# A change to a kernel

A Trainium2 kernel in Tile. Each change is traced through the code before it is run; then its result is given, and at the end why.

## The inputs

From the reference program:

~~~python
D_MODEL = 2048
BATCH = 1
SEQ = 512
DEPTH = 1
GLA_HEADS = 4
GLA_DK = 128
GLA_DV = 256
GLA_RANK = 16
GLA_TAU = 16.0
GLA_CHUNK = 64
DIFF_HEADS = 4
DIFF_DQK = 128
DIFF_DV = 2 * DIFF_DQK
Q_BLOCK = 128
D_FF = 5632
CONV_W = 3
EPS = 1e-6
GLA_QK = GLA_HEADS * GLA_DK
GLA_V = GLA_HEADS * GLA_DV
DIFF_QK = DIFF_HEADS * 2 * DIFF_DQK
DIFF_V = DIFF_HEADS * DIFF_DV
MIX_WIDTH = GLA_V + DIFF_V
IN_SPLITS = (GLA_QK, GLA_QK, GLA_V, GLA_V, GLA_RANK, DIFF_QK, DIFF_QK, DIFF_V)
IN_COLS = sum(IN_SPLITS)
kernel_name = 'hybrid_gla_diffattn_convffn'
_drawn_inputs = setup_inputs
def setup_inputs(seed: int = 0) -> dict:
    key = jax.random.key(seed)
    ks = jax.random.split(key, 20)
    nrm = lambda k, shape: jax.random.normal(k, shape, jnp.float32)
    gain = lambda k, n: 1.0 + 0.1 * nrm(k, (DEPTH, n))
    return {
        'x': nrm(ks[0], (BATCH, SEQ, D_MODEL)),
        'attn_pre_norm': gain(ks[1], D_MODEL),
        'w_in': nrm(ks[2], (DEPTH, D_MODEL, IN_COLS)) * D_MODEL ** -0.5,
        'w_alpha_up': nrm(ks[3], (DEPTH, GLA_RANK, GLA_QK)) * GLA_RANK ** -0.5,
        'b_alpha': 0.1 * nrm(ks[4], (DEPTH, GLA_QK)),
        'gla_norm': gain(ks[5], GLA_DV),
        'lambda_q1': 0.1 * nrm(ks[6], (DEPTH, DIFF_DQK)),
        'lambda_k1': 0.1 * nrm(ks[7], (DEPTH, DIFF_DQK)),
        'lambda_q2': 0.1 * nrm(ks[8], (DEPTH, DIFF_DQK)),
        'lambda_k2': 0.1 * nrm(ks[9], (DEPTH, DIFF_DQK)),
        'diff_norm': gain(ks[10], DIFF_DV),
        'w_o': nrm(ks[11], (DEPTH, MIX_WIDTH, D_MODEL)) * MIX_WIDTH ** -0.5,
        'attn_post_norm': gain(ks[12], D_MODEL),
        'ffn_pre_norm': gain(ks[13], D_MODEL),
        'w_ffn_in': nrm(ks[14], (DEPTH, D_MODEL, 2 * D_FF)) * D_MODEL ** -0.5,
        'conv_w': nrm(ks[15], (DEPTH, CONV_W, D_FF)) * CONV_W ** -0.5,
        'conv_b': 0.02 * nrm(ks[16], (DEPTH, D_FF)),
        'w_ffn_out': nrm(ks[17], (DEPTH, D_FF, D_MODEL)) * D_FF ** -0.5,
        'ffn_post_norm': gain(ks[18], D_MODEL),
    }
def setup_inputs(seed=0):
    import zlib
    import numpy as np
    out = dict(_drawn_inputs(seed))
    spreads = {}
    factors = {'conv_b': 4.942}
    for name, (base, spread) in spreads.items():
        noise = np.random.default_rng([zlib.crc32(name.encode()), seed]).standard_normal(out[name].shape)
        drawn = base * np.exp(spread * noise) if base else spread * noise
        out[name] = __import__('jax').numpy.asarray(drawn.astype(out[name].dtype))
    for name, factor in factors.items():
        out[name] = (out[name] * factor).astype(out[name].dtype)
    return out
~~~

## The kernel

This version passes the check below. Parts that the changes do not touch are left out, as marked.

~~~python
import math
from contextlib import ExitStack
import concourse.bass as bass
import concourse.tile as tile
from concourse import mybir
from concourse.masks import make_identity
from concourse._compat import with_exitstack
F32 = mybir.dt.float32
F32R = mybir.dt.float32r
U8 = mybir.dt.uint8
AF = mybir.ActivationFunctionType
ALU = mybir.AluOpType
AX = mybir.AxisListType
PSUM = bass.MemoryType.PSUM
P = 128
D = 2048
S = 512
NT = S // P
KT = D // P
EPS = 1e-6
GH, GDK, GDV, RANK = 4, 128, 256, 16
TAU = 16.0
DH, DQK, DDV = 4, 128, 256
DFF = 5632
NF = DFF // P
LAMBDA_INIT = 0.8 - 0.6 * math.exp(0.0)
# ... lines 27 to 32 stand in the diff
                 attn_post_norm, ffn_pre_norm, w_ffn_in, conv_w, conv_b, w_ffn_out,
                 ffn_post_norm, out):
    nc = tc.nc
    x2, out2 = x[0], out[0]
    w_in3 = w_in[0].rearrange("(k p) c -> p k c", p=P)
# ... lines 38 to 40 left out
    def dma(o, i):
        return nc.sync.dma_start(out=o, in_=i)
# ... lines 43 to 45 left out
    tt = nc.vector.tensor_tensor
    ts = nc.vector.tensor_scalar
    stt = nc.vector.scalar_tensor_tensor
    mm = nc.tensor.matmul
    small = ctx.enter_context(tc.tile_pool(name="small", bufs=8))
    const = ctx.enter_context(tc.tile_pool(name="const", bufs=1))
    psm = ctx.enter_context(tc.tile_pool(name="psm", bufs=4, space=PSUM))
    psa = ctx.enter_context(tc.tile_pool(name="psa", bufs=4, space=PSUM))
    wpool = ctx.enter_context(tc.tile_pool(name="w", bufs=6))
    ident = const.tile([P, P + 72], F32, name="ident")[:, :P]
# ... lines 56 to 59 left out
    cols = const.tile([P, 4 + 4 * NF], F32, name="cols")
    ah = const.tile([P, NT, KT, P], F32R, name="ah")
    al = const.tile([P, NT, KT, P], F32R, name="al")
    def bank(pool=None):
        return (pool or psa).tile([P, 512], F32, name="bank", tag="bank")
    SHIFT = {0: 0, 64: 16, -64: 112}
    small_pools = []
    side = [64]
    def narrow_place():
        side[0] = -side[0]
        return side[0]
    fill = []
    pace = [0.0, 0.0]
# ... lines 73 to 82 left out
    def drain():
        while fill:
            for _ in fill.pop(0):
                pass
    def load(src, a):
        raw = wpool.tile([P, GR], F32, name="raw", tag="raw", bufs=4)
        dma(raw.rearrange("p (a b) -> p a b", a=a), src)
        return raw
    def granule(src, a, raw=None, spare=None, place=0):
        if raw is None:
            raw = load(src, a)
        if spare in small_pools:
            hi, lo = (spare.tile([P, GR], F32R, name=v, tag="split") for v in ("whi", "wlo"))
        else:
            o = SHIFT[place]
            hi, lo = ((spare or wpool).tile([P, GR + 128], F32R, name=v, tag="split")[:, o:o + GR]
                      for v in ("whi", "wlo"))
        act(hi, raw, AF.Copy)
        tt(lo, raw, hi.bitcast(F32), ALU.subtract)
        r = "p (a b) -> p a b"
        return hi.rearrange(r, a=a), lo.rearrange(r, a=a)
# ... lines 104 to 109 left out
    def split(hi, lo, src):
        act(hi, src, AF.Copy)
        tt(lo, src, hi.bitcast(F32), ALU.subtract)
    def transpose_into_act(src, t, slot0, n):
        for g in range(0, n, 4):
            m = min(4, n - g)
            b = bank()
            for j in range(m):
                nc.tensor.transpose(b[:, j * P:(j + 1) * P], src[:, (g + j) * P:(g + j + 1) * P], ident)
            bv = b[:, :m * P].rearrange("p (k c) -> p k c", k=m)
# ... lines 120 to 141 stand in the diff
    def mm_n(banks, t, g, w):
        for k in range(2):
            s = 2 * g + k
            st, sp = s == 0, s == KT - 1
# ... lines 146 to 148 left out
    def proj_n(w3, col, emit, order=tuple(range(KT)), first=0, banks=None):
        if banks is None:
            banks = [bank(psm) for _ in range(NT)]
        for g in range(first, KT // 2):
            w = granule(w3[:, order[2 * g]:order[2 * g] + 2, col:col + 512], 2)
            for t in range(NT):
                mm_n(banks, t, g, w)
# ... lines 156 to 175 stand in the diff
        rs, raws, w = {}, {}, {}
        banks = [bank(psm) for _ in range(NT)]
        col = C_GV + 512 * c
        def load_x(t):
            for i in range(2):
                dma(xts[t][:, H2[i]], x2[t * P:(t + 1) * P, H2[i]])
        def load_w(*gs):
# ... lines 183 to 189 stand in the diff
                act(jb, xts[t][:, H2[i]], AF.Square, accum_out=ss[:, i:i + 1])
            sm = small.tile([P, 1], F32, name="ss", tag="ss")
            nc.gpsimd.tensor_tensor(sm, ss[:, 0:1], ss[:, 1:2], ALU.add)
            rs[t] = rsqrt_mean(sm, D)
        def scale(t, *ps):
            for i in ps:
                stt(xts[t][:, H4[i]], xts[t][:, H4[i]], rs[t], gb[:, H4[i]], ALU.mult, ALU.mult)
        def turn(t, *ps):
            for i in ps:
                transpose_into_act(xts[t][:, H4[i]], t, 4 * i, 4)
        def prods(t, *gs):
            for g in gs:
                mm_n(banks, t, g, w[g])
# ... lines 203 to 241 left out
        scale(3, 2, 3)
        prods(3, 2)
        turn(3, 2, 3)
        prods(3, 3)
# ... lines 246 to 260 stand in the diff
        nc.vector.memset(m, 1.0)
        nc.gpsimd.affine_select(m, m, [[-2 * hs, nb], [0, hs]], ALU.is_ge, 0.0, base=0, channel_multiplier=1)
# ... lines 263 to 269 stand in the diff
    bcast_row(gnb, gla_norm[0])
    dnb = mx1.tile([P, DDV], F32, name="dnb")
    bcast_row(dnb, diff_norm[0])
    ts(dnb, dnb, 1.0 - LAMBDA_INIT, None, ALU.mult)
# ... lines 274 to 291 left out
    cb = bank()
    nc.tensor.transpose(cb[:, 0:4], ba, ident[:4, :4])
    for i in range(4):
        nc.tensor.transpose(cb[:, 4 + i * NF:4 + (i + 1) * NF], rows[:, i, :], ident[:NF, :NF])
# ... lines 296 to 358 stand in the diff
            nb = S // (2 * hs)
            lb = bank()
            for c in range(4):
                mm(lb[:, c * 64:(c + 1) * 64], d[:, c * P:(c + 1) * P], qe[:, c * 64:(c + 1) * 64],
                   start=True, stop=True)
            scv = sc.rearrange("p c (n x) -> p (c n) x", x=2 * hs)[:, :, hs:]
            nc.vector.copy_predicated(scv, masks[:, li, :].rearrange(v, n=nb),
                                      lb[:, :256].rearrange(v, n=nb))
        act(eb, b, AF.Exp, scale=1.0 / TAU)
# ... lines 368 to 374 stand in the diff
            cur = nxt
# ... lines 376 to 384 stand in the diff
            level(li, hs, *cur)
            yield
# ... lines 387 to 412 stand in the diff
                    stt(ns, st, eb[:, c * P + P - 1:c * P + P], pk[:, :GDV], ALU.mult, ALU.add)
# ... lines 414 to 429 stand in the diff
                nm = small.tile([P, 1], F32, name="nm", tag="nm")
                ts(nm, mxv, -SC, None, ALU.mult)
# ... lines 432 to 442 left out
        def turn(qb, p):
            nk = (qb + 1) * P
# ... lines 445 to 470 stand in the diff
            for j, f in enumerate(stages):
                qb = i - 3 + j
                if 0 <= qb < NT:
                    r = f(qb, held[j])
                    if j:
# ... lines 476 to 529 stand in the diff
    small_pools.append(sp2)
    wp = wo.enter_context(tc.tile_pool(name="wo", bufs=1, reuse_waits="tile"))
    m = [wp.tile([P, D], F32, name=f"m{t}") for t in range(NT)]
# ... lines 533 to 537 left out
    def evac_m(c, t, b):
        sl = slice(512 * c, 512 * (c + 1))
        tt(m[t][:, sl], b, g1[:, sl], ALU.mult)
        act(b, b, AF.Square, accum_out=ssm[t][:, c:c + 1])
    order = [(s + 8) % 16 for s in range(KT)]
# ... lines 543 to 545 left out
        banks = [bank(psm) for _ in range(NT)]
# ... lines 547 to 549 left out
        def prods(t, *gs):
            for g in gs:
                mm_n(banks, t, g, w[g])
# ... lines 553 to 573 left out
        def weights_f(d, c0, g, spare=None):
# ... lines 575 to 633 left out
    rp = ctx.enter_context(tc.tile_pool(name="rp", bufs=4, reuse_waits="tile"))
    fp = ctx.enter_context(tc.tile_pool(name="fa", bufs=2, reuse_waits="tile"))
    sums = ExitStack()
    so = sums.enter_context(tc.tile_pool(name="so", bufs=1, reuse_waits="tile"))
# ... lines 638 to 640 left out
    def pair_tile():
        return fp.tile([P, 2, S], F32, name="u", tag="u", bufs=6)
    def flat_tile():
        return pair_tile().rearrange("p n t -> p (n t)")
    def conv(c, b, f):
        act(c, b, AF.Identity, bias=conv_col(3, f), scale=conv_col(2, f))
        stt(c[:, 1:], b[:, :S - 1], conv_col(1, f), c[:, 1:], ALU.mult, ALU.add)
        stt(c[:, 2:], b[:, :S - 2], conv_col(0, f), c[:, 2:], ALU.mult, ALU.add)
        act(c, c, AF.Gelu_apprx_tanh)
    def first_pair(pr):
# ... lines 651 to 664 left out
                emit_b(n, *bb[n])
        else:
# ... lines 667 to 679 stand in the diff
            def blk(r, c):
                return [v[:, 2 * r + i, HK * c:HK * (c + 1), :].bitcast(F32) for v in (ah, al)]
            a11, a12, a21, a22 = blk(0, 0), blk(0, 1), blk(1, 0), blk(1, 1)
# ... lines 683 to 703 left out
            yield
    first_pair(0)
    fill.append(up_sums())
# ... lines 707 to 826 stand in the diff
        a11, a21, a12, a22 = u0[:, :, T[0]], u0[:, :, T[1]], u1[:, :, T[0]], u1[:, :, T[1]]
        def put(n, src):
            dma(sd[c][n][:, i, :].rearrange("p (n t) -> p n t", n=2), src)
        def add(n, x, y, op):
            t = fp.tile([P, 2, 256], F32, name=n, tag="p1" if gi == NG - 1 and n in ("s7", "s3") else "sum", bufs=2)
            tt(t, x, y, op)
            put(n, t)
            return t
        put("a11", a11)
        put("a12", a12)
        put("a22", a22)
        s5 = add("s5", a21, a22, ALU.subtract)
        s2 = add("s2", s5, a11, ALU.subtract)
        add("s7", a11, a21, ALU.subtract)
        add("s3", s2, a12, ALU.add)
    place = {"a11": (0, 0), "s5": (1, 0), "s2": (0, 1), "s3": (1, 1), "s7": (2, 0), "a12": (3, 0), "a22": (2, 1)}
# ... lines 843 to 846 left out
        raw = staged[c, n] = ff.tile([P, GR], F32, name="st", tag="st", bufs=4)
# ... lines 848 to 853 left out
        sh, sl = (piece(v, *place[op]) for v in (ah, al))
# ... lines 855 to 866 left out
    def down_unit(c, cb):
        def block(i, j, g):
            gi = 2 * c + 1 + g
            col = 1024 * cb + 512 * j
            return w_y3[:, 4 * gi + 2 * i:4 * gi + 2 * i + 2, col:col + 512]
        def chain(ch):
            return [bank(psm if ch == "x" else psa) for _ in range(2)]
        def out(seg, b):
            for j in range(2):
                if seg == "x0":
                    into(accp[j][:, 512 * cb:512 * (cb + 1)], b[j], 1, c == 0)
                    continue
# ... lines 879 to 885 stand in the diff
        if i == 0:
            u.x0()
            u.z0()
        u.y0()
        u.z1()
        if nxt is None:
            sums.close()
            ff = ctx.enter_context(tc.tile_pool(name="ff", bufs=2, reuse_waits="tile"))
# ... lines 894 to 927 left out
    sp3 = ff
# ... lines 929 to 931 left out
        nxt = downs[i + 1] if i + 1 < len(downs) else None
# ... lines 933 to 936 left out
        first = i % 2 == 0
# ... lines 938 to 977 left out
        jk = fp.tile([P, S], F32, name="jk6", tag="p1", bufs=2)
        act(jk, a, AF.Square, accum_out=ssf[t][:, c:c + 1])
# ... lines 980 to 992 left out
        x1 = {t: v[:, h].rearrange("p k c -> p (k c)").bitcast(F32)
              for t, (v, h) in enumerate(((ah, 1), (al, 1), (ah, 2), (al, 2)))}
# ... lines 995 to 1021 left out
    whole = []
    for q, at in enumerate(((3, 1), (0, 0))):
        raw = ff.tile([P, GR], F32, name="st", tag="st", bufs=4)
# ... lines 1025 to 1034 left out
def kernel(**inputs):
# ... lines 1036 to 1042 left out
    for name in _INS:
        a = _np.ascontiguousarray(inputs[name])
        arrays[f"in_{name}_dram"] = a
        args.append(nc.dram_tensor(f"in_{name}_dram", a.shape, _mybir.dt.from_np(a.dtype), kind="ExternalInput").ap())
    for i, (shape, dtype) in enumerate(_OUTS):
        dt = _mybir.dt.from_np(_np.dtype(dtype))
        args.append(nc.dram_tensor(f"out_{i}_dram", shape, dt, kind="ExternalOutput").ap())
# ... lines 1050 to 1054 left out
~~~

## The check

Each version is built for the chip and then run in the instruction-level simulator with its race detector on. The run must end, and the outputs must be finite and agree with the reference within bounds. A version can fail by a data race, a semaphore race, a deadlock, NaN or inf, wrong values, a read of memory that it has not written, or a refusal by the build. The simulator fills memory that was never written with NaN and refuses most reads of bytes that still belong to an earlier tile. Tile gives a tile its slot at its first write; tiles of one tag take their slots in the order in which the code first writes them, while other ready work may be reordered; a deadlock over slots is found when the kernel is built.

## Change 1, to the kernel above

~~~diff
--- before.py
+++ after.py
@@ -27,6 +27,8 @@
 C_GQ, C_GK, C_GV, C_GG, C_GA, C_DQ, C_DK, C_DV = 0, 512, 1024, 2048, 3072, 3088, 4112, 5136
 GR = 1024
 LEVELS = [64, 32, 16, 8, 4, 2, 1]
+STRASSEN_HEADS = 2
+GLA_PACE, DIFF_PACE = 2.3, 0.95
 @with_exitstack
 def hybrid_layer(ctx: ExitStack, tc: tile.TileContext, x, attn_pre_norm, w_in, w_alpha_up, b_alpha,
                  gla_norm, lambda_q1, lambda_k1, lambda_q2, lambda_k2, diff_norm, w_o,
@@ -120,22 +122,23 @@
             split(ah[:, t, slot0 + g:slot0 + g + m, :], al[:, t, slot0 + g:slot0 + g + m, :], bv)
     def bcast_row(tile_ap, row):
         dma(tile_ap, row.partition_broadcast(P))
-    def mm_t(banks, g, w, t0, t1):
+    def mm_t(banks, g, w, t0, t1, first=0, last=KT // 4 - 1):
         for n in range(2):
             for k in range(4):
                 kk = 4 * g + k
                 wh = w[0][:, k, n * P:(n + 1) * P]
                 wl = w[1][:, k, n * P:(n + 1) * P]
                 o = banks[n][:, t0 * P:t1 * P].rearrange("p (t c) -> p t c", c=P)
-                st, sp = kk == 0, kk == KT - 1
+                st, sp = k == 0 and g == first, k == 3 and g == last
                 mm(o, wh, ah[:, t0:t1, kk, :], start=st, stop=False)
                 mm(o, wh, al[:, t0:t1, kk, :], start=False, stop=False)
                 mm(o, wl, ah[:, t0:t1, kk, :], start=False, stop=sp)
-    def proj_t(w3, col, emit):
+    def proj_t(w3, col, emit, order=tuple(range(KT // 4))):
         banks = [bank(psm) for _ in range(2)]
-        for g in range(KT // 4):
-            mm_t(banks, g, granule(w3[:, 4 * g:4 * g + 4, col:col + 256], 4), 0, NT)
-            if g == KT // 4 - 1:
+        for g in order:
+            w = granule(w3[:, 4 * g:4 * g + 4, col:col + 256], 4)
+            mm_t(banks, g, w, 0, NT, order[0], order[-1])
+            if g == order[-1]:
                 for n in range(2):
                     emit(n, banks[n])
             step()
@@ -156,20 +159,133 @@
                 if g == KT // 2 - 1:
                     emit(t, banks[t])
             step()
+    turn = [0]
+    ff = sp3 = None
+    room = {}
+    def load_t(src, a):
+        raw = room["rt"].tile([P, GR], F32, name="rt", tag="rt", bufs=4)
+        dma(raw.rearrange("p (a b) -> p a b", a=a), src)
+        return raw
+    class Unit:
+        def __init__(self, a, block, prods, chain, out, narrow=True):
+            self.narrow = narrow
+            self.a, self.block, self.prods, self.chain, self.out = a, block, prods, chain, out
+            self.banks, self.b22 = {}, None
+        def run(self, seg, op, raws):
+            c = seg[0]
+            if seg[1] == "0":
+                self.banks[c] = self.chain(c)
+            for g in range(2):
+                turn[0] += 1
+                hl = granule(None, self.a, raws[g], spare=sp3 if sp3 and turn[0] % 4 == 0 else None,
+                             place=narrow_place() if self.narrow else 0)
+                self.prods(self.banks[c], op, g, hl, seg[1] == "0")
+        def more(self, raws, j):
+            for g in range(2):
+                nc.gpsimd.dma_start(out=raws[g].rearrange("p (a b) -> p a b", a=self.a),
+                                    in_=self.block(0, j, g), accum_op=ALU.add)
+        def x0(self):
+            self.t = [load_t(self.block(0, 0, g), self.a) for g in range(2)]
+            self.run("x0", "a11", self.t)
+            self.more(self.t, 1)
+        def z0(self):
+            self.out("x0", self.banks["x"])
+            self.run("z0", "s5", self.t)
+            self.out("z0", self.banks["z"])
+        def fetch(self):
+            self.b22 = [load(self.block(1, 1, g), self.a) for g in range(2)]
+        def y0(self):
+            if self.b22 is None:
+                self.fetch()
+            for g in range(2):
+                tt(self.t[g], self.t[g], self.b22[g], ALU.add)
+            self.run("y0", "s2", self.t)
+            self.out("y0", self.banks["y"])
+        def z1(self):
+            self.run("z1", "s3", self.b22)
+            self.more(self.b22, 1)
+            self.out("z1", self.banks["z"])
+        def x1(self):
+            self.b21 = [load(self.block(1, 0, g), self.a) for g in range(2)]
+            self.run("x1", "a12", self.b21)
+            self.out("x1", self.banks["x"])
+        def y1(self):
+            self.run("y1", "s7", self.b22)
+            self.out("y1", self.banks["y"])
+            for g in range(2):
+                tt(self.t[g], self.t[g], self.b21[g], ALU.add)
+        def y2(self):
+            self.run("y2", "a22", self.t)
+            self.out("y2", self.banks["y"])
+    NOW = dict(skip_group_check=True)
+    HK = KT // 2
+    part = {"a11": (0, 0), "a12": (0, 1), "s7": (1, 0), "a22": (1, 1)}
+    up = {}
+    for n, (i, j) in part.items():
+        up[n] = tuple(v[:, 2 * i:2 * i + 2, HK * j:HK * (j + 1), :] for v in (ah, al))
+    def up_room(pool):
+        for n in ("s5", "s2", "s3"):
+            up[n] = tuple(pool.tile([P, 2, HK, P], F32R, name=f"{n}{v}", bufs=1) for v in "hl")
+    def up_prods(b, op, g, w, start):
+        sh, sl = up[op]
+        for n in range(2):
+            o = b[:, 256 * n:256 * (n + 1)].rearrange("p (t c) -> p t c", c=P)
+            for k in range(4):
+                wh = w[0][:, k, n * P:(n + 1) * P]
+                wl = w[1][:, k, n * P:(n + 1) * P]
+                kk = 4 * g + k
+                mm(o, wh, sh[:, :, kk, :], start=start and kk == 0 and n == 0, stop=False, **NOW)
+                mm(o, wh, sl[:, :, kk, :], start=False, stop=False, **NOW)
+                mm(o, wl, sh[:, :, kk, :], start=False, stop=kk == HK - 1, **NOW)
+    def token_prods(b, op, g, w, start):
+        sh, sl = up[op]
+        for n in range(2):
+            o = b[:, 256 * n:256 * (n + 1)]
+            for k in range(4):
+                kk = 4 * g + k
+                wh, wl = (v[:, k, :] for v in w)
+                mm(o, sh[:, n, kk, :], wh, start=start and kk == 0 and n == 0, stop=False, **NOW)
+                mm(o, sh[:, n, kk, :], wl, start=False, stop=False, **NOW)
+                mm(o, sl[:, n, kk, :], wh, start=False, stop=kk == HK - 1, **NOW)
+    def seven(ch):
+        return bank(psa if ch == "y" else psm)
+    def quarters(quad, copy, done):
+        p1 = []
+        def out(seg, v):
+            if seg == "x0":
+                p1.append(copy())
+                act(p1[0], v, AF.Copy)
+            elif seg == "z0":
+                tt(quad(1, 1), v, p1[0], ALU.subtract)
+            elif seg == "y0":
+                stt(quad(0, 1), v, -1.0, p1[0], ALU.mult, ALU.subtract)
+            elif seg == "z1":
+                tt(quad(0, 1), quad(0, 1), v, ALU.add)
+            elif seg == "x1":
+                act(quad(0, 0), v, AF.Copy)
+            elif seg == "y1":
+                tt(quad(1, 1), quad(1, 1), v, ALU.subtract)
+                done(1)
+            elif seg == "y2":
+                tt(quad(1, 0), v, p1[0], ALU.add)
+                done(0)
+        return lambda seg, b: out(seg, b.rearrange("p (n t) -> p n t", n=2))
+    dram = ctx.enter_context(tc.tile_pool(name="dram", bufs=1, space=bass.MemoryType.DRAM))
+    gqd, gkd, bd, dqd, dkd = ([dram.tile([P, 2, S], F32, name=f"{n}{i}") for i in range(m)]
+                              for n, m in (("gqd", 2), ("gkd", 2), ("bd", 2), ("dqd", 4), ("dkd", 4)))
+    gvd, dvd = ([dram.tile([P, NT, 256], F32, name=f"{n}{h}") for h in range(4)] for n in ("gvd", "dvd"))
+    dod = [dram.tile([P, 2, S], F32, name=f"dod{h}") for h in range(DH)]
+    a21d = [dram.tile([P, 2, HK, P], F32, name=f"a21{v}") for v in "hl"]
     mixer = ExitStack()
-    sp1 = mixer.enter_context(tc.tile_pool(name="sp1", bufs=2))
-    small_pools.append(sp1)
     mx1 = mixer.enter_context(tc.tile_pool(name="mx1", bufs=1))
-    mx = mixer.enter_context(tc.tile_pool(name="mx", bufs=6))
+    start = ExitStack()
+    sa = start.enter_context(tc.tile_pool(name="sa", bufs=2))
+    small_pools.append(sa)
     def big8(name):
-        return mx.tile([P, 2048], F32, name=name, tag="big8", bufs=6)
-    def qk_tile(name):
-        return mx.tile([P, S], F32, name=name, tag="qk", bufs=6)
-    def tmp(name, shape=(P, S)):
-        return mx.tile(list(shape), F32, name=name, tag="tmp")
+        return sa.tile([P, 2048], F32, name=name, tag="big8", bufs=5)
     def first_half(c):
         gb = big8("gb")
-        jb = big8("jb")[:, :1024]
+        jb = sa.tile([P, GR], F32, name="jb", bufs=1)
         xts = [big8("xt") for _ in range(NT)]
         H2 = [slice(1024 * i, 1024 * (i + 1)) for i in range(2)]
         H4 = [slice(512 * i, 512 * (i + 1)) for i in range(4)]
@@ -183,7 +299,7 @@
             for g in gs:
                 raws[g] = load(w_in3[:, 2 * g:2 * g + 2, col:col + 512], 2)
         def weights(g):
-            w[g] = granule(None, 2, raws[g], spare=sp1 if g == 3 else None)
+            w[g] = granule(None, 2, raws[g], spare=sa if g == 3 else None)
         def square(t):
             ss = small.tile([P, 2], F32, name="ss2", tag="ss2", bufs=4)
             for i in range(2):
@@ -246,15 +362,17 @@
         return banks
     with tc.manual_schedule(engines=IN_ORDER):
         banks = first_half(0)
-    gv = [big8("gv").rearrange("p (t e) -> p t e", t=NT) for _ in range(2)]
-    def gv_out(c):
-        return lambda t, b: act(gv[c][:, t, :], b, AF.Copy)
-    proj_n(w_in3, C_GV, gv_out(0), first=4, banks=banks)
+    gvs = sa.tile([P, NT, 512], F32, name="gvs", bufs=1)
+    def gv_out(t, b):
+        act(gvs[:, t, :], b, AF.Copy)
+        for e in range(2):
+            dma(gvd[e][:, t, :], gvs[:, t, 256 * e:256 * (e + 1)])
+    proj_n(w_in3, C_GV, gv_out, first=4, banks=banks)
     dist = mx1.tile([P, S], F32, name="dist")
     nc.gpsimd.iota(dist, [[-1, S]], base=S - P, channel_multiplier=1, allow_small_or_imprecise_dtypes=True)
     nc.gpsimd.affine_select(dist, dist, [[-1, S]], ALU.is_ge, 1e34, base=S - P, channel_multiplier=1)
     masks = mx1.tile([P, 7, 4 * 64], U8, name="masks")
-    setup = big8("setup")
+    setup = sa.tile([P, 2048], F32, name="setup", bufs=1)
     for li, hs in enumerate(LEVELS):
         nb = 64 // hs
         m = setup[:, 1024 + 64 * li:1024 + 64 * (li + 1)]
@@ -263,7 +381,7 @@
         nc.gpsimd.affine_select(m, m, [[2 * hs, nb], [0, hs]], ALU.is_ge, 0.0, base=hs - 1, channel_multiplier=-1)
         nc.vector.tensor_copy(masks[:, li, :].rearrange("p (c x) -> p c x", c=4),
                               m[:, None, :].to_broadcast([P, 4, 64]))
-    keep = mx1.tile([P, S], F32, name="keep")
+    keep = mx1.tile([P, S + 64], F32, name="keep")[:, :S]
     nc.vector.memset(keep, 1.0)
     nc.vector.memset(keep.rearrange("p (c x) -> p c x", c=4)[:, :, 0:1], 0.0)
     gnb = mx1.tile([P, GDV], F32, name="gnb")
@@ -296,63 +414,166 @@
     nc.vector.tensor_copy(cols, cb[:, :4 + 4 * NF])
     def conv_col(i, f):
         return cols[:, 4 + i * NF + f:4 + i * NF + f + 1]
-    bcs = big8("bcum")
-    bcum = [bcs[:, h * S:(h + 1) * S] for h in range(GH)]
+    start.close()
+    sums = ExitStack()
+    so = sums.enter_context(tc.tile_pool(name="so", bufs=1, reuse_waits="tile"))
+    room["rt"] = rq = sums.enter_context(tc.tile_pool(name="rq", bufs=4, reuse_waits="tile"))
+    mb = sums.enter_context(tc.tile_pool(name="mb", bufs=2, reuse_waits="tile"))
+    up_room(so)
+    def pair_tile(name="u"):
+        return mb.tile([P, 2, S], F32, name=name, tag="u", bufs=4)
+    def spare_t(name, dt=F32):
+        return rq.tile([P, GR], dt, name=name, tag="rt", bufs=4)
     def forget_gate():
-        gar = tmp("gar").rearrange("p (k r) -> p k r", r=RANK)[:, :KT, :]
+        gar = mb.tile([P, S], F32, name="gar", tag="qs", bufs=2)[:, :256].rearrange("p (k r) -> p k r", r=RANK)
         dma(gar, w_in3[:, :, C_GA:C_GA + RANK])
-        gas = mx.tile([P, KT, 80], F32R, name="gas", tag="big8", bufs=6)
+        gas = spare_t("gas", F32R)[:, :KT * 48].rearrange("p (k r) -> p k r", r=48)
         nc.vector.memset(gas.bitcast(F32), 0.0)
-        split(gas[:, :, 0:RANK], gas[:, :, 64:64 + RANK], gar)
-        wup = mx.tile([80, GH * GDK], F32, name="wup", tag="tmp")
+        split(gas[:, :, 0:RANK], gas[:, :, 32:32 + RANK], gar)
+        both = spare_t("wup")
+        wup = both[:48, :S]
         nc.vector.memset(wup, 0.0)
         dma(wup[0:RANK, :], w_alpha_up[0])
-        dma(wup[64:64 + RANK, :], w_alpha_up[0])
+        dma(wup[32:32 + RANK, :], w_alpha_up[0])
         yield
         gab = bank()
-        gav = gab[:80, :].rearrange("p (t c) -> p t c", c=P)
+        gav = gab[:48, :].rearrange("p (t c) -> p t c", c=P)
         for k in range(KT):
             mm(gav, gas[:, k, :], ah[:, :, k, :], start=k == 0, stop=False)
             mm(gav, gas[:, k, :], al[:, :, k, :], start=False, stop=k == KT - 1)
-        gaT = mx.tile([80, S], F32, name="gaT", tag="tmp")
-        nc.vector.tensor_copy(gaT, gab[:80, :])
+        gaT = both[:48, S:]
+        nc.vector.tensor_copy(gaT, gab[:48, :])
         yield
-        a = big8("za")
-        for h in range(GH):
-            zb = bank()
-            mm(zb, wup[:, h * P:(h + 1) * P], gaT, start=True, stop=True)
-            bcol = cols[:, h:h + 1]
-            act(a[:, h * S:(h + 1) * S], zb, AF.Abs, bias=bcol)
-            ts(bcum[h], zb, bcol, 0.0, ALU.add, ALU.min)
-            if h % 2:
-                yield
-        act(a, a, AF.Exp, scale=-1.0)
-        act(a, a, AF.Ln, bias=1.0)
-        yield
-        for h in range(GH):
-            m = a[:, h * S:(h + 1) * S]
-            tt(m, bcum[h], m, ALU.subtract)
-            nc.vector.tensor_tensor_scan(bcum[h], keep, m, 0.0, ALU.mult, ALU.add)
-            if h % 2:
-                yield
-    oa = [big8("oa").rearrange("p (t e) -> p t e", t=NT) for _ in range(2)]
-    def gla_head(h, q, k):
-        b = bcum[h]
+        for hp in range(2):
+            a, bc = pair_tile("za"), pair_tile("bc")
+            for i in range(2):
+                h = 2 * hp + i
+                zb = bank()
+                mm(zb, wup[:, h * P:(h + 1) * P], gaT, start=True, stop=True)
+                bcol = cols[:, h:h + 1]
+                act(a[:, i, :], zb, AF.Abs, bias=bcol)
+                ts(bc[:, i, :], zb, bcol, 0.0, ALU.add, ALU.min)
+            yield
+            act(a, a, AF.Exp, scale=-1.0)
+            act(a, a, AF.Ln, bias=1.0)
+            yield
+            tt(a, bc, a, ALU.subtract)
+            for i in range(2):
+                nc.vector.tensor_tensor_scan(bc[:, i, :], keep, a[:, i, :], 0.0, ALU.mult, ALU.add)
+            dma(bd[hp], bc)
+            yield
+    s7raw = []
+    def mixer_sums():
+        for i in range(2):
+            def whole(r, c):
+                t = pair_tile("w").rearrange("p n (k c) -> p (n k) c", c=P)
+                h, l = (v[:, 2 * r + i, HK * c:HK * (c + 1), :].bitcast(F32) for v in (ah, al))
+                nc.gpsimd.tensor_tensor(t, h, l, ALU.add)
+                return t
+            def put(n, q):
+                split(up[n][0][:, i], up[n][1][:, i], q)
+            a21, q = whole(1, 0), whole(1, 1)
+            tt(q, a21, q, ALU.subtract)
+            put("s5", q)
+            yield
+            a11 = whole(0, 0)
+            r = spare_t("s7r").rearrange("p (k c) -> p k c", c=P)
+            tt(r, a11, a21, ALU.subtract)
+            s7raw.append(r)
+            tt(q, q, a11, ALU.subtract)
+            put("s2", q)
+            yield
+            a12 = whole(0, 1)
+            tt(q, q, a12, ALU.add)
+            put("s3", q)
+            yield
+    def plain_qk(dsts, col, i0, order=tuple(range(4))):
+        def emit(n, b):
+            t = mb.tile([P, S], F32, name="qs", tag="qs", bufs=2)
+            act(t, b, AF.Copy)
+            dma(dsts[i0][:, n, :], t)
+        proj_t(w_in3, col, emit, order)
+    def mix_unit(cols2, dsts, prods):
+        st = {}
+        T = [slice(0, 256), slice(256, 512)]
+        by_token = prods is token_prods
+        def block(i, j, g):
+            return w_in3[:, HK * i + 4 * g:HK * i + 4 * g + 4, cols2[j]:cols2[j] + 256]
+        def tile_of(j):
+            if j not in st:
+                st[j] = pair_tile()
+                if by_token:
+                    st[j] = st[j].rearrange("p n (t e) -> p (n t) e", e=256)
+            return st[j]
+        def quad(half, j):
+            return tile_of(j)[:, 2 * half:2 * half + 2, :] if by_token else tile_of(j)[:, :, T[half]]
+        def copy():
+            return mb.tile([P, 2, 256], F32, name="p1", tag="p1", bufs=2)
+        def done(j):
+            dma(dsts[j], st[j])
+        return Unit(4, block, prods, seven, quarters(quad, copy, done))
+    fill.append(forget_gate())
+    fill.append(mixer_sums())
+    pace[0] = 1.7
+    plain_qk(gqd, C_GQ, 0)
+    plain_qk(gkd, C_GK, 0)
+    drain()
+    for v, d in zip((ah, al), a21d):
+        dma(d, v[:, 2:4, :HK, :].bitcast(F32))
+    units = [mix_unit((C_GQ + 256, C_GK + 256), (gqd[1], gkd[1]), up_prods),
+             mix_unit((C_GV + 512, C_GV + 768), gvd[2:4], token_prods)]
+    units += [mix_unit((C_DV + 512 * g, C_DV + 512 * g + 256), dvd[2 * g:2 * g + 2], token_prods) for g in range(2)]
+    units += [mix_unit((C_DQ + 256 * h, C_DK + 256 * h), (dqd[h], dkd[h]), up_prods) for h in range(STRASSEN_HEADS)]
+    for i, u in enumerate(units):
+        nxt = units[i + 1] if i + 1 < len(units) else None
+        if i == 0:
+            u.x0()
+            u.z0()
+        u.y0()
+        u.z1()
+        if i == 0:
+            for k, r in enumerate(s7raw):
+                split(up["s7"][0][:, k], up["s7"][1][:, k], r)
+        u.x1()
+        u.y1()
+        if nxt is not None:
+            nxt.x0()
+            u.y2()
+            nxt.z0()
+        else:
+            for v, d in zip((ah, al), a21d):
+                dma(v[:, 2:4, :HK, :].bitcast(F32), d)
+            u.y2()
+    sums.close()
+    mc = mixer.enter_context(tc.tile_pool(name="mc", bufs=2, reuse_waits="tile"))
+    oa = [mc.tile([P, NT, 512], F32, name=f"oa{c}", bufs=1) for c in range(2)]
+    def tg(name):
+        return mc.tile([P, S], F32, name=name, tag="tg", bufs=4)
+    def td(name):
+        return mc.tile([P, S], F32, name=name, tag="td", bufs=5)
+    def row(tag, src):
+        t = mc.tile([P, S], F32, name=tag, tag=tag, bufs=6)
+        dma(t, src)
+        return t
+    SG = GDK ** -0.5
+    def gla_load(h):
+        return [row("gr", v[h // 2][:, h % 2, :]) for v in (gqd, gkd, bd)]
+    def gla_head(h, q, k, b):
         bc = b.rearrange("p (c x) -> p c x", c=4)
         v = "p (n x) -> p n x"
-        eb = mx.tile([P, S], F32, name="eb", tag="eb", bufs=1)
-        sc = mx.tile([P, 4, P], F32, name="sc", tag="sc", bufs=1)
+        eb = mc.tile([P, S], F32, name="eb", tag="eb", bufs=1)
+        sc = mc.tile([P, 4, P], F32, name="sc", tag="sc", bufs=1)
         def prepare(hs):
             nb = S // (2 * hs)
             bv = b.rearrange(v, n=nb)
             ref = bv[:, :, hs - 1:hs].to_broadcast([P, nb, hs])
-            d = tmp("d")
+            d = tg("d")
             dv = d.rearrange(v, n=nb)
             tt(dv[:, :, :hs], ref, bv[:, :, :hs], ALU.subtract)
             tt(dv[:, :, hs:], bv[:, :, hs:], ref, ALU.subtract)
             act(d, d, AF.Exp, scale=1.0 / TAU)
-            qe = tmp("qe", (P, 256))
-            tt(qe.rearrange(v, n=nb), dv[:, :, hs:], q.rearrange(v, n=nb)[:, :, hs:], ALU.mult)
+            qe = mc.tile([P, 256], F32, name="qe", tag="qe", bufs=2)
+            stt(qe.rearrange(v, n=nb), dv[:, :, hs:], SG, q.rearrange(v, n=nb)[:, :, hs:], ALU.mult, ALU.mult)
             tt(d, d, k, ALU.mult)
             return d, qe
         def level(li, hs, d, qe):
@@ -368,7 +589,7 @@
         sb = bank()
         for c in range(4):
             mm(sb[:, c * P:(c + 1) * P], k[:, c * P:(c + 1) * P], q[:, c * P:(c + 1) * P], start=True, stop=True)
-        tt(sc, sb.rearrange("p (c x) -> p c x", c=4), ident[:, None, :].to_broadcast([P, 4, P]), ALU.mult)
+        stt(sc, sb.rearrange("p (c x) -> p c x", c=4), SG, ident[:, None, :].to_broadcast([P, 4, P]), ALU.mult, ALU.mult)
         nxt = prepare(LEVELS[0])
         yield
         for li, hs in enumerate(LEVELS):
@@ -376,9 +597,9 @@
             if li + 1 < len(LEVELS):
                 nxt = prepare(LEVELS[li + 1])
             else:
-                qb = tmp("qb")
-                tt(qb, q, eb, ALU.mult)
-                kd = tmp("kd")
+                qb = tg("qb")
+                stt(qb, q, SG, eb, ALU.mult, ALU.mult)
+                kd = tg("kd")
                 tt(kd.rearrange("p (c x) -> p c x", c=4), bc[:, :, P - 1:P].to_broadcast([P, 4, P]), bc, ALU.subtract)
                 act(kd, kd, AF.Exp, scale=1.0 / TAU)
                 tt(kd, kd, k, ALU.mult)
@@ -387,26 +608,28 @@
         kb = bank()
         for c in range(3):
             nc.tensor.transpose(kb[:, c * P:(c + 1) * P], kd[:, c * P:(c + 1) * P], ident)
-        kT = tmp("kT")
+        kT = tg("kT")
         act(kT[:, :3 * P], kb[:, :3 * P], AF.Copy)
         yield
+        vt = mc.tile([P, NT, GDV], F32, name="gv", tag="gv", bufs=1)
+        dma(vt, gvd[h])
         g, e0 = h // 2, (h % 2) * GDV
         st = None
         for c in range(4):
-            vc = gv[g][:, c, e0:e0 + GDV]
+            vc = vt[:, c, :]
             po = bank()
             if c:
                 mm(po[:, :GDV], qb[:, c * P:(c + 1) * P], st, start=True, stop=False)
             mm(po[:, :GDV], sc[:, c, :], vc, start=c == 0, stop=True)
             ss = small.tile([P, 1], F32, name="ss", tag="ss")
-            jk = mx.tile([P, GDV], F32, name="jk", tag="jk", bufs=2)
+            jk = mc.tile([P, GDV], F32, name="jk", tag="jk", bufs=2)
             act(jk, po[:, :GDV], AF.Square, accum_out=ss)
             r = rsqrt_mean(ss, GDV)
             stt(oa[g][:, c, e0:e0 + GDV], po[:, :GDV], r, gnb, ALU.mult, ALU.mult)
             if c < 3:
                 pk = bank()
                 mm(pk[:, :GDV], kT[:, c * P:(c + 1) * P], vc, start=True, stop=True)
-                ns = mx.tile([P, GDV], F32, name="st", tag="st", bufs=2)
+                ns = mc.tile([P, GDV], F32, name="st", tag="st", bufs=2)
                 if c == 0:
                     nc.vector.tensor_copy(ns, pk[:, :GDV])
                 else:
@@ -414,16 +637,19 @@
                 st = ns
             yield
     SC = DQK ** -0.5
-    def diff_head(h, q, k, v, dst):
+    def diff_load(h):
+        return ([row("dr", dqd[h][:, n, :]) for n in range(2)], [row("dr", dkd[h][:, n, :]) for n in range(2)])
+    def diff_head(h, q, k, after):
         slope = 2.0 ** (-8.0 * (h + 1) / DH)
-        e0 = (h % 2) * DDV
+        v = mc.tile([P, NT, DDV], F32, name="dv", tag="dv", bufs=2)
+        dma(v, dvd[h])
         def probs(qb):
             nk = (qb + 1) * P
             ps, ls = [], []
             for c in range(2):
                 sb = bank()
                 mm(sb[:, :nk], q[c][:, qb * P:(qb + 1) * P], k[c][:, :nk], start=True, stop=True)
-                s = tmp("s")
+                s = td("s")
                 stt(s[:, :nk], dist[:, S - nk:], -slope / SC, sb[:, :nk], ALU.mult, ALU.add)
                 mxv = small.tile([P, 1], F32, name="mxv", tag="mxv")
                 nc.vector.reduce_max(mxv, s[:, :nk], axis=AX.X)
@@ -445,26 +671,27 @@
             tb = bank()
             for j in range(qb + 1):
                 nc.tensor.transpose(tb[:, j * P:(j + 1) * P], p[:, j * P:(j + 1) * P], ident)
-            aT = tmp("aT")
+            aT = td("aT")
             act(aT[:, :nk], tb[:, :nk], AF.Copy)
             return aT
         def values(qb, aT):
             po = bank()
             for j in range(qb + 1):
-                mm(po[:, :DDV], aT[:, j * P:(j + 1) * P], v[:, j, e0:e0 + DDV], start=j == 0, stop=j == qb)
+                mm(po[:, :DDV], aT[:, j * P:(j + 1) * P], v[:, j, :], start=j == 0, stop=j == qb)
             ss = small.tile([P, 1], F32, name="ss", tag="ss")
-            jk = mx.tile([P, GDV], F32, name="jk", tag="jk", bufs=2)
+            jk = mc.tile([P, GDV], F32, name="jk", tag="jk", bufs=2)
             act(jk, po[:, :DDV], AF.Square, accum_out=ss)
             r = rsqrt_mean(ss, DDV)
-            on = mx.tile([P, DDV], F32, name="on", tag="jk", bufs=2)
+            on = mc.tile([P, DDV], F32, name="on", tag="on", bufs=2)
             stt(on, po[:, :DDV], r, dnb, ALU.mult, ALU.mult)
             return on
         def store(qb, on):
             ob = bank()
             for j in range(2):
                 nc.tensor.transpose(ob[:, j * P:(j + 1) * P], on[:, j * P:(j + 1) * P], ident)
-            act(dst[:, 2 * (h % 2):2 * (h % 2) + 2, qb * P:(qb + 1) * P],
-                ob[:, :2 * P].rearrange("p (j c) -> p j c", j=2), AF.Copy)
+            o = mc.tile([P, 2, P], F32, name="do", tag="do", bufs=2)
+            act(o, ob[:, :2 * P].rearrange("p (j c) -> p j c", j=2), AF.Copy)
+            dma(dod[h][:, :, qb * P:(qb + 1) * P], o)
         stages = (store, values, turn)
         held = [None] * 3
         for i in range(NT + 3):
@@ -476,54 +703,76 @@
                         held[j - 1] = r
             if i < NT:
                 held[2] = probs(i)
-            yield
-    def gla_qk(hp):
-        q = [qk_tile("gq") for _ in range(2)]
-        proj_t(w_in3, C_GQ + 256 * hp, lambda n, b: act(q[n], b, AF.Copy, scale=GDK ** -0.5))
-        k = [qk_tile("gk") for _ in range(2)]
-        proj_t(w_in3, C_GK + 256 * hp, lambda n, b: act(k[n], b, AF.Copy))
-        for i in range(2):
-            fill.append(gla_head(2 * hp + i, q[i], k[i]))
-    def diff_v(g):
-        dv = big8("dv").rearrange("p (t e) -> p t e", t=NT)
-        proj_n(w_in3, C_DV + 512 * g, lambda t, b: act(dv[:, t, :], b, AF.Copy))
-        dst = big8("dst").rearrange("p (j s) -> p j s", j=4)
-        return dv, dst
-    def diff_qk(h, dv, dst):
-        q = [qk_tile("dq") for _ in range(2)]
-        proj_t(w_in3, C_DQ + 256 * h, lambda n, b: act(q[n], b, AF.Copy))
-        k = [qk_tile("dk") for _ in range(2)]
-        proj_t(w_in3, C_DK + 256 * h, lambda n, b: act(k[n], b, AF.Copy))
-        fill.append(diff_head(h, q, k, dv, dst))
+            if i == NT - 1:
+                after()
+            yield
+    heads_done = [0, STRASSEN_HEADS]
+    def gla_chain():
+        nxt = gla_load(0)
+        for h in range(GH):
+            cur = nxt
+            if h + 1 < GH:
+                nxt = gla_load(h + 1)
+            yield from gla_head(h, *cur)
+            heads_done[0] = h + 1
+    def diff_chain():
+        nxt = {0: diff_load(0)}
+        def after(h):
+            def f():
+                if h + 1 < DH and h + 1 < heads_done[1]:
+                    nxt[h + 1] = diff_load(h + 1)
+            return f
+        for h in range(DH):
+            while h >= heads_done[1]:
+                yield
+            if h not in nxt:
+                nxt[h] = diff_load(h)
+            yield from diff_head(h, *nxt.pop(h), after(h))
+    chains = [[gla_chain(), GLA_PACE, 0.0], [diff_chain(), DIFF_PACE, 0.0]]
+    def both():
+        while chains:
+            for c in list(chains):
+                c[2] += c[1]
+                while c[2] >= 1.0:
+                    c[2] -= 1.0
+                    if next(c[0], 0) == 0:
+                        chains.remove(c)
+                        break
+            yield
+    def stage_qk(dsts, col, h, order=tuple(range(4))):
+        def emit(n, b):
+            t = mc.tile([P, S], F32, name="qs", tag="sg", bufs=2)
+            act(t, b, AF.Copy)
+            dma(dsts[h][:, n, :], t)
+        proj_t(w_in3, col + 256 * h, emit, order)
     def gate(c, t, b):
-        sg = tmp("sg")
+        sg = mc.tile([P, S], F32, name="sg", tag="sg", bufs=2)
         act(sg, b, AF.Sigmoid)
         tt(sg, sg, b, ALU.mult)
         tt(oa[c][:, t, :], oa[c][:, t, :], sg, ALU.mult)
-    fill.append(forget_gate())
-    gla_qk(0)
-    pace[0] = 1.7
-    proj_n(w_in3, C_GV + 512, gv_out(1))
-    gla_qk(1)
-    dsts = []
-    for g in range(2):
-        dv, dst = diff_v(g)
-        dsts.append(dst)
-        diff_qk(2 * g, dv, dst)
-        pace[0] = 1.0
-        diff_qk(2 * g + 1, dv, dst)
+    fill.append(both())
+    pace[0], pace[1] = 1.0, 0.0
+    for h in range(STRASSEN_HEADS, DH):
+        late = (2, 3, 0, 1) if h == STRASSEN_HEADS else (0, 1, 2, 3)
+        stage_qk(dqd, C_DQ, h, late)
+        stage_qk(dkd, C_DK, h)
+        heads_done[1] = h + 1
+    def gates(c):
+        def emit(t, b):
+            while heads_done[0] < 2 * c + 2:
+                next(fill[0])
+            gate(c, t, b)
+        return emit
     for c in range(2):
-        proj_n(w_in3, C_GG + 512 * c, lambda t, b, c=c: gate(c, t, b))
+        proj_n(w_in3, C_GG + 512 * c, gates(c))
     drain()
-    for g in range(2):
-        for j in range(4):
-            s = 4 * g + j
-            split(ah[:, :, s, :], al[:, :, s, :], dsts[g][:, j, :].rearrange("p (t c) -> p t c", c=P))
+    for s in range(2 * DH):
+        src = row("gr" if s < 6 else "dr", dod[s // 2][:, s % 2, :])
+        split(ah[:, :, s, :], al[:, :, s, :], src.rearrange("p (t c) -> p t c", c=P))
     for c in range(2):
         for t in range(NT):
             transpose_into_act(oa[c][:, t, :], t, 8 + 4 * c, 4)
     mixer.close()
-    dram = ctx.enter_context(tc.tile_pool(name="dram", bufs=1, space=bass.MemoryType.DRAM))
     x1d = [dram.tile([P, D], F32, name=f"x1d{t}") for t in range(NT)]
     wo = ExitStack()
     sp2 = wo.enter_context(tc.tile_pool(name="sp2", bufs=8, reuse_waits="tile"))
@@ -667,13 +916,9 @@
             proj_t(w_f3, 256 * pr, emit_a)
             proj_t(w_f3, DFF + 256 * pr, emit_b)
         dma(ud0[:, 2 * pr:2 * pr + 2, :], c)
-    HK = KT // 2
-    part = {"a11": (0, 0), "a12": (0, 1), "s7": (1, 0), "a22": (1, 1)}
-    up = {}
-    for n, (i, j) in part.items():
-        up[n] = tuple(v[:, 2 * i:2 * i + 2, HK * j:HK * (j + 1), :] for v in (ah, al))
-    for n in ("s5", "s2", "s3"):
-        up[n] = tuple(so.tile([P, 2, HK, P], F32R, name=f"{n}{v}", bufs=1) for v in "hl")
+    room["rt"] = rp
+    up_room(so)
+    held = {}
     s7raw = []
     def up_sums():
         for i in range(2):
@@ -707,120 +952,33 @@
     pace[0] = 1.0
     first_pair(1)
     drain()
-    def load_t(src, a):
-        raw = rp.tile([P, GR], F32, name="rt", tag="rt", bufs=4)
-        dma(raw.rearrange("p (a b) -> p a b", a=a), src)
-        return raw
-    turn = [0]
-    ff = sp3 = None
-    class Unit:
-        def __init__(self, a, block, prods, chain, out):
-            self.narrow = prods is up_prods
-            self.a, self.block, self.prods, self.chain, self.out = a, block, prods, chain, out
-            self.banks, self.b22 = {}, None
-        def run(self, seg, op, raws):
-            c = seg[0]
-            if seg[1] == "0":
-                self.banks[c] = self.chain(c)
-            for g in range(2):
-                turn[0] += 1
-                hl = granule(None, self.a, raws[g], spare=sp3 if sp3 and turn[0] % 4 == 0 else None,
-                             place=narrow_place() if self.narrow else 0)
-                self.prods(self.banks[c], op, g, hl, seg[1] == "0")
-        def more(self, raws, j):
-            for g in range(2):
-                nc.gpsimd.dma_start(out=raws[g].rearrange("p (a b) -> p a b", a=self.a),
-                                    in_=self.block(0, j, g), accum_op=ALU.add)
-        def x0(self):
-            self.t = [load_t(self.block(0, 0, g), self.a) for g in range(2)]
-            self.run("x0", "a11", self.t)
-            self.more(self.t, 1)
-        def z0(self):
-            self.out("x0", self.banks["x"])
-            self.run("z0", "s5", self.t)
-            self.out("z0", self.banks["z"])
-        def fetch(self):
-            self.b22 = [load(self.block(1, 1, g), self.a) for g in range(2)]
-        def y0(self):
-            if self.b22 is None:
-                self.fetch()
-            for g in range(2):
-                tt(self.t[g], self.t[g], self.b22[g], ALU.add)
-            self.run("y0", "s2", self.t)
-            self.out("y0", self.banks["y"])
-        def z1(self):
-            self.run("z1", "s3", self.b22)
-            self.more(self.b22, 1)
-            self.out("z1", self.banks["z"])
-        def x1(self):
-            self.b21 = [load(self.block(1, 0, g), self.a) for g in range(2)]
-            self.run("x1", "a12", self.b21)
-            self.out("x1", self.banks["x"])
-        def y1(self):
-            self.run("y1", "s7", self.b22)
-            self.out("y1", self.banks["y"])
-            for g in range(2):
-                tt(self.t[g], self.t[g], self.b21[g], ALU.add)
-        def y2(self):
-            self.run("y2", "a22", self.t)
-            self.out("y2", self.banks["y"])
-    NOW = dict(skip_group_check=True)
-    def up_prods(b, op, g, w, start):
-        sh, sl = up[op]
-        for n in range(2):
-            o = b[:, 256 * n:256 * (n + 1)].rearrange("p (t c) -> p t c", c=P)
-            for k in range(4):
-                wh = w[0][:, k, n * P:(n + 1) * P]
-                wl = w[1][:, k, n * P:(n + 1) * P]
-                kk = 4 * g + k
-                mm(o, wh, sh[:, :, kk, :], start=start and kk == 0 and n == 0, stop=False, **NOW)
-                mm(o, wh, sl[:, :, kk, :], start=False, stop=False, **NOW)
-                mm(o, wl, sh[:, :, kk, :], start=False, stop=kk == HK - 1, **NOW)
-    held = {}
     def up_unit(gi, br):
         col0 = DFF * br + 512 * gi
         T = [slice(0, 256), slice(256, 512)]
         st = {}
         def block(i, j, g):
             return w_f3[:, HK * i + 4 * g:HK * i + 4 * g + 4, col0 + 256 * j:col0 + 256 * (j + 1)]
-        def chain(c):
-            return bank(psa if c == "y" else psm)
-        def out(seg, b):
-            v = b.rearrange("p (n t) -> p n t", n=2)
-            if seg == "x0":
-                st["p1"] = fp.tile([P, 2, 256], F32, name="p1", tag="p1", bufs=2)
-                act(st["p1"], v, AF.Copy)
-            elif seg == "z0":
-                st["u1"] = pair_tile()
-                tt(st["u1"][:, :, T[1]], v, st["p1"], ALU.subtract)
-            elif seg == "y0":
-                stt(st["u1"][:, :, T[0]], v, -1.0, st["p1"], ALU.mult, ALU.subtract)
-            elif seg == "z1":
-                tt(st["u1"][:, :, T[0]], st["u1"][:, :, T[0]], v, ALU.add)
-            elif seg == "x1":
-                st["u0"] = pair_tile()
-                act(st["u0"][:, :, T[0]], v, AF.Copy)
-            elif seg == "y1":
-                tt(st["u1"][:, :, T[1]], st["u1"][:, :, T[1]], v, ALU.subtract)
-                if br == 0:
-                    activate(1)
-                else:
-                    product(1)
-            elif seg == "y2":
-                tt(st["u0"][:, :, T[1]], v, st["p1"], ALU.add)
-                if br == 0:
-                    activate(0)
-                else:
-                    product(0)
-                    token_sums(gi, st["u0"], st["u1"])
+        def quad(half, j):
+            if j not in st:
+                st[j] = pair_tile()
+            return st[j][:, :, T[half]]
+        def copy():
+            return fp.tile([P, 2, 256], F32, name="p1", tag="p1", bufs=2)
+        def done(j):
+            if br == 0:
+                activate(j)
+            else:
+                product(j)
+                if j == 0:
+                    token_sums(gi, st[0], st[1])
         def activate(j):
             c = held[gi, j] = pair_tile()
             for n in range(2):
-                conv(c[:, n, :], st[f"u{j}"][:, n, :], 4 * gi + 2 * j + n)
+                conv(c[:, n, :], st[j][:, n, :], 4 * gi + 2 * j + n)
         def product(j):
-            u = st[f"u{j}"]
+            u = st[j]
             tt(u, u, held.pop((gi, j)), ALU.mult)
-        return Unit(4, block, up_prods, chain, out)
+        return Unit(4, block, up_prods, seven, quarters(quad, copy, done))
     def token_sums(gi, u0, u1):
         c, i = (gi - 1) // 2, (gi - 1) % 2
         T = [slice(0, 256), slice(256, 512)]
@@ -879,7 +1037,7 @@
                 half, col, sign = {"z0": (1, 1, 1), "y0": (0, 1, -1), "z1": (0, 1, 1), "x1": (0, 0, 1),
                                    "y1": (1, 1, -1), "y2": (1, 0, 1)}[seg]
                 into(quarter(acc[2 * half + j], 2 * cb + col), b[j], sign, c == 0 and seg in ("z0", "y0", "x1", "y2"))
-        return Unit(2, block, down_prods, chain, out)
+        return Unit(2, block, down_prods, chain, out, narrow=False)
     ups = [up_unit(gi, br) for gi in range(1, NG) for br in range(2)]
     for i, u in enumerate(ups):
         nxt = ups[i + 1] if i + 1 < len(ups) else None
~~~

### Trace

1. The hunks in order.
- Constants `STRASSEN_HEADS`, `GLA_PACE` and `DIFF_PACE` are added.
- `mm_t`/`proj_t` take `first`/`last`/`order`.
- `Unit`, `up_prods` and `load_t` move up. `token_prods`, `quarters`, `room` and the DRAM tiles gqd..dod and a21d are new.
- `sp1`/`mx` give way to pool `sa` (big8, jb, gvs, setup).
- `keep` grows to 576 columns.
- `sa` closes, then pools so, rq (tag rt) and mb (u, qs, p1) open. The forget gate packs at 32 instead of 80/64. `mixer_sums` and the mixer units are added.
- Pool `mc` takes tags tg, td, gr, dr and others. The heads load from DRAM, and chains and gates are reordered.
- In the FFN, `up_unit` uses `quarters`, and `narrow=False` is set for the down units.

2. `mm_t`. With order (2,3,0,1), first=2 and last=1. `st` is true at g=2, k=0 (kk=8), for each n in its own bank. `sp` is true at g=1, k=3 (kk=7). All 16 kk occur once, and `emit` runs at g=1. With defaults, first=0 and last=3 give kk 0 and 15, as before.

3. Do any matmuls in the unit banks meet stale PSUM bits? `token_prods` sets start only at kk=0, n=0, g=0. The Trainium skill's PSUM page says this clears the bits of the whole bank in the written quadrants. The output covers 128 partitions, so n=1 finds clear bits and overwrites. Continuations x1, z1, y1 and y2 use start=False on the same bank, so they add. `seven` takes x and z from psm (4) and y from psa. At `nxt.x0()` the live psm banks are at most the old pair and one new one.

4. Quadrant mapping. For up units, `quad(half, j)` is `tile_of(j)[:, :, T[half]]`: z0 to (1,1), y0 and z1 to (0,1), x1 to (0,0), y2 to (1,0). This matches the removed u1/T[1], u1/T[0], u0/T[0], u0/T[1]. For tokens, the pair tile [128,2,512] becomes [128,4,256], and the half picks token tiles 0:2 or 2:4. The bank's n is the token tile, so the 256 columns match e. `done(1)` follows y1 and `done(0)` follows y2, when both halves are written.

5. Operand sums: s5=a21-a22, s2=s5-a11, s7=a11-a21, s3=s2+a12, as in `token_sums`. `whole` reads [128,8,128] from ah and al on GpSimd, SBUF only, which is legal. The in-place updates of q for s2 and s3 follow `put`, which reads it.

6. Who holds a21 while s7 occupies `ah[:, 2:4, :8]`? `dma(d, v[:, 2:4, :HK, :].bitcast(F32))` saves it after `drain()` and before the units. The split of `s7raw` comes after unit 0's z1 and y1 reads it. The last branch restores after `u.y1()`. `y2` reads only a22, columns 8 to 15. The first later projection starts at groups 2,3 and reaches 0,1 afterwards. a21d are pool tiles, so the DMA dependencies are tracked. Both sides are F32 views, so no cast is asked of a sync DMA.

7. Slots of rt (4). First writes: gas, both, s7r, s7r. Unit 0's two t tiles take the slots of gas and both, free once the gate drains. Unit 1's `x0` needs two while unit 0's t waits for y2. The s7r pair was released by the split before unit 0's x1, so two are free. Later units alternate two and two. Raw (4) holds b22 and b21, and the next fetch is in `nxt.y0`, after y1 and y2.

8. Slots of u (4). The gate uses za, bc, za, bc. The sums use a21, q, a11, a12, and the next trip's a21 follows its last reader. Units hold st[1] and st[0], and the next st[1] comes at `nxt.z0`. p1 (2): the old one ends at y2, before the next copy.

9. Forget gate. gas is 16*48=768 columns of 1024, memset whole, with hi at 0:16 and lo at 32:48. wup has rows 0:16 and 32:48 filled and zeros between. gaT occupies columns 512:1024 of the same tile, written from all 48 bank rows. The contraction yields (hi+lo) times the weight. Engine operands start at partition 0.

10. Head indices. gqd[0] holds heads 0,1 from `plain_qk`; the unit at C_GQ+256 fills gqd[1]. gvd[0:2] come from `gv_out` by 256 columns, and gvd[2:4] from +512 and +768. dvd pairs come per g. dqd/dkd 0,1 come from units and 2,3 from `stage_qk`. bd[hp] holds 2hp+i. Every row read by a head has a writer earlier in the code: `heads_done[1]` rises only after both stage calls.

11. Scaling. q is now raw. SG enters at qe, the diagonal sc and qb, once per path; the state uses k alone. The `stt` on sb has one PSUM input.

12. Slots in mc. gr 6: three current and three next. dr 6: a head takes four, and four more are asked in `after()`. Is 4+4 over 6 a deadlock? `after()` runs at i=3 after `probs(3)`, the last reader of q and k, so the wait is on earlier work only. tg 4: d, qb and kd live, then kT after the last level. td 5: two s and the aT/p in flight. qe 2: current and next. gv 1 and dv 2 wait on earlier heads.

13. Python flow. `both` compares `next(c[0],0)==0`; a yield gives None, so only an ended chain is removed. In `gates`, the loop advances `fill[0]` until the GLA count reaches 2 or 4. GLA always progresses, and the count is set before its chain ends. By then `heads_done[1]` is 4, so `drain()` also ends. oa[c] is complete before each gate.

14. Space in bytes. Printed const and wpool: 800+720+65536*2/2 (ah and al together 65536)+16384+27648=111088. That product needs checking: each of ah and al is 4*16*128*4=32768, so 65536 is right. mx1 is 2048+1792+2304+1024+1024=8192. The sums phase is 49152+16384+24576=90112, total 209392. mc is also 90112: oa 16384, tg 8192, td 10240, gr and dr 24576, eb/sc/qe 6144, gv 4096, jk/st/on/do 8192, dv 8192, sg 4096. The old mixer printed 209136, so growth is 256 bytes. The limit is near 212992, and 3600 bytes remain for `small` and unprinted tiles, nearly as before. sa is 69632 and fits.

15. Output side. dod[h] is written per qb over both j, then read whole as [128,512] and rearranged to [128,4,128]. FFN: `st[0]`, `st[1]` replace u0, u1; `up_room(so)` rebinds s5, s2, s3; `room["rt"]=rp` precedes the loads. `narrow` stays true for up and false for down.

16. Weighing. No step reached a failure. The riskiest new access is the overwrite of a21 by s7, closed by the save before the units and the restore before `u.y2()`. The remaining doubt is the few hundred bytes of space and the F32 restore feeding F32R matmuls, on which the Trainium skill does not say. The forecast is a pass.

Verdict before the run: it passes the check (chance of passing: 77 in 100).

### Result

The version passed the check.

## Why change 1 passed

A near version was refused by the build:

~~~text
ValueError: only gpsimd can initiate dmas that cast (dtypes that differ, or float32r to float32r), but attempted to cast in_=AP(tensor=Tile(name='ah_79', shape=VecI64([128, 4, 16, 128]), dtype=dt.float32r, base_partition=0, manual_sbuf_range=None, manual_base_name=None, donated_from=None), offset=4096, ap=[[8192, 128], [2048, 2], [128, 8], [1, 128]], const_val=None, runtime_checks=(), dep_tracking_offset=None) to out=AP(tensor=Tile(name='a21h_109', shape=VecI64([128, 2, 8, 128]), dtype=dt.float32r, base_partition=0, manual_sbuf_range=None, manual_base_name=None, donated_from=None), offset=0, ap=[[2048, 128], [1024, 2], [128, 8], [1, 128]], const_val=None, runtime_checks=(), dep_tracking_offs [cut]
~~~

From that version to this one:

~~~diff
--- before.py
+++ after.py
@@ -276,5 +276,5 @@
     gvd, dvd = ([dram.tile([P, NT, 256], F32, name=f"{n}{h}") for h in range(4)] for n in ("gvd", "dvd"))
     dod = [dram.tile([P, 2, S], F32, name=f"dod{h}") for h in range(DH)]
-    a21d = [dram.tile([P, 2, HK, P], F32R, name=f"a21{v}") for v in "hl"]
+    a21d = [dram.tile([P, 2, HK, P], F32, name=f"a21{v}") for v in "hl"]
     mixer = ExitStack()
     mx1 = mixer.enter_context(tc.tile_pool(name="mx1", bufs=1))
@@ -520,5 +520,5 @@
     drain()
     for v, d in zip((ah, al), a21d):
-        dma(d, v[:, 2:4, :HK, :])
+        dma(d, v[:, 2:4, :HK, :].bitcast(F32))
     units = [mix_unit((C_GQ + 256, C_GK + 256), (gqd[1], gkd[1]), up_prods),
              mix_unit((C_GV + 512, C_GV + 768), gvd[2:4], token_prods)]
@@ -543,5 +543,5 @@
         else:
             for v, d in zip((ah, al), a21d):
-                dma(v[:, 2:4, :HK, :], d)
+                dma(v[:, 2:4, :HK, :].bitcast(F32), d)
             u.y2()
     sums.close()
~~~

The easiest place to break is the save and restore of a21. The unit operand `"s7": (1, 0)` is a view of `ah` and `al` over token tiles 2:4 and slots 0:8, so splitting `s7raw` overwrites the bytes that later projections still need. They are saved by `dma(d, v[:, 2:4, :HK, :].bitcast(F32))` before the units and restored before the last `u.y2()`, which reads only slots 8 to 15. The helper `dma` is `nc.sync.dma_start`.

The near version had `a21d` as F32R and no bitcast. Its message names that pair, `ah_79` to `a21h_109`, both float32r, and gives the rule: only gpsimd may start DMAs that cast, "or float32r to float32r". The skill's DMA page agrees: a float32r source is read as float32, so a float32r destination always casts, and a cast needs SWDGE.

Here the DRAM tiles are F32 and both copies view SBUF as F32, so nothing casts, while `up_prods` and `mm_t` still read the F32R tiles. The restore line of the near version was not reached by the message; that it would be refused alike follows from the same rule (not run).

Space also holds: the printed mixer tiles come to 209392 bytes per partition, against 209136 before.

On a chip. No chip run of this version is shown, and a pass in the simulator leaves that open.

The trace in hindsight. The forecast was right. Step 6 decided it: it paired the save with the restore and noted "Both sides are F32 views, so no cast is asked of a sync DMA", which is the point on which the near version was refused. It did not state that float32r to float32r counts as a cast. The totals of step 14 recount to 111088, 8192, 90112, 209392 and 209136. The result settles step 16's two doubts for the build and simulator: the space fits, and the F32 restore may feed F32R matmuls. Steps 8 and 13 leaned on `step()`, whose lines are left out, for how `fill` advances; step 14 left `small` and other unprinted tiles uncounted.

To carry over. When a change spills float32r SBUF tiles to DRAM and back on a sync queue, check the dtype of both sides of each copy: float32r to float32r counts as a cast and is refused off gpsimd, while float32 views of both sides are plain copies.
